# A change to a kernel

A Trainium2 kernel in raw Bass. Each change is traced through the code before it is run; then its result is given, and at the end why.

## The inputs

From the reference program:

~~~python
D_MODEL = 1024
BATCH = 1
SEQ = 512
DEPTH = 1
SSD_EXPAND = 2
D_SSD = SSD_EXPAND * D_MODEL
SSD_HEADDIM = 64
SSD_HEADS = D_SSD // SSD_HEADDIM
SSD_GROUPS = 8
SSD_STATE = 128
SSD_CONV = 4
SSD_CHUNK = 128
D_XBC = D_SSD + 2 * SSD_GROUPS * SSD_STATE
POOL_WINDOWS = (2, 4, 8, 16)
POOL_GROUPS = len(POOL_WINDOWS)
D_POOL = D_MODEL
POOL_GDIM = D_POOL // POOL_GROUPS
N_BRANCHES = 2
SPLIT_OFFSETS = (D_SSD, D_SSD + D_XBC, D_SSD + D_XBC + SSD_HEADS, D_SSD + D_XBC + SSD_HEADS + D_POOL)
D_IN_PROJ = D_SSD + D_XBC + SSD_HEADS + D_POOL + N_BRANCHES * D_MODEL
N_EXPERTS = 64
TOP_K = 8
N_EXPERT_GROUPS = 8
EXPERTS_PER_GROUP = N_EXPERTS // N_EXPERT_GROUPS
TOPK_GROUPS = 4
D_EXPERT = 256
D_SHARED = 256
ROUTED_SCALE = 2.5
MOE_BLOCK = 128
N_ADA = 6
EPS = 1e-6
DEPTH_2 = 2
N_A = DEPTH_2 // 2
N_B = DEPTH_2 - N_A
PLE_DIM = 256
RWKV_HEAD = 64
RWKV_HEADS = D_MODEL // RWKV_HEAD
DECAY_LORA = 64
ICLR_LORA = 64
GN_EPS = 64e-5
DIFF_HEAD = 64
ROPE_DIMS = DIFF_HEAD // 4
def setup_inputs(seed=0):
    out = dict(first_inputs(seed))
    for name, value in second_inputs(seed + 1).items():
        if name != "x":
            out[name + "_2"] = value
    return out
def setup_inputs(seed=0):
    import zlib
    import numpy as np
    out = dict(_drawn_inputs(seed))
    spreads = {}
    factors = {'D_skip': 3.647,
     'ssd_norm_g': 2.738,
     'pool_scale': 2.736,
     'norm_post_2': 3.162,
     'a_lnx_g_2': 3.975,
     'a_lnx_b_2': 2.958,
     'kv_norm_2': 3.965,
     'b_subln_2': 7.096,
     'ple_norm_2': 3.332}
    for name, (base, spread) in spreads.items():
        noise = np.random.default_rng([zlib.crc32(name.encode()), seed]).standard_normal(out[name].shape)
        drawn = base * np.exp(spread * noise) if base else spread * noise
        out[name] = jnp.asarray(drawn.astype(out[name].dtype))
    for name, factor in factors.items():
        out[name] = (out[name] * factor).astype(out[name].dtype)
    return out
~~~

## The kernel

This version passes the check below. Parts that the changes do not touch are left out, as marked.

~~~python
import numpy as np
import concourse.bass as bass
from concourse import mybir
F32 = mybir.dt.float32
I32 = mybir.dt.int32
ALU = mybir.AluOpType
ACT = mybir.ActivationFunctionType
AX = mybir.AxisListType
ds = bass.ds
P, T, D, KD, NT = 128, 512, 1024, 8, 4
HEAD = 64
E_ALL, F_E = 64, 256
# ... lines 13 to 17 left out
class Signal:
    def __init__(self, nc, book, name, by=1, first=0):
        self.sem, self.book, self.name, self.by, self.n = nc.alloc_semaphore(name), book, name, by, 0
        self.known = book.setdefault(name, {})
        self.named = {}
    def tick(self, *key):
        self.n += self.by
        if key:
            assert key not in self.named, (self.name, key)
            self.named[key] = self.n
        return self.sem, self.by
    def at(self, *key):
        if key not in self.named and key not in self.known:
            self.book.setdefault("unknown", set()).add((self.name, key))
        return self.sem, self.named.get(key, self.known.get(key, 1))
    def now(self):
        return self.sem, self.n
    def all(self):
        return self.sem, self.known.get("all", 1)
# ... lines 37 to 40 left out
class Steps:
    def __init__(self, K, name):
        make = lambda e: K.new_signal(f"{name}_{e}", 1)
        self.pe, self.act, self.dve, self.pool = make("products"), make("activations"), make("vectors"), make("pool")
FIRST = 4096
class Turns(Signal):
    first = FIRST
    def at(self, key, i):
        return self.sem, self.first + self.named.get((key,), self.known.get((key,), self.by)) + i * self.known.get("all", self.by)
    def now(self, i):
        return self.sem, self.first + self.n + i * self.known.get("all", self.by)
class TurnSteps:
    def __init__(self, K):
        self.pe, self.act, self.dve = K.new_turns("turn_products", 1), K.new_turns("turn_activations", 1), K.new_turns("turn_vectors", 1)
SPANS = ((0, 128), (0, 96), (96, 128), (0, 64), (64, 128), (0, 32), (32, 64))
def const_table():
# ... lines 57 to 66 left out
    first = sum(x.shape[1] for x in parts)
# ... lines 68 to 117 left out
class Weights:
    N = 6
    def __init__(self, K):
        self.K, self.next = K, 0
        self.slots = [K.sb(f"weights{n}", [P, 2048]) for n in range(self.N)]
        self.arrived = [K.new_signal(f"weights{n}_arrived") for n in range(self.N)]
        self.last = K.book.setdefault("weights_last", {})
    def take(self, n):
        self.next += n
        return self.next - n
    def tile(self, i, rows, cols):
        return self.slots[i % self.N][:, 0:rows * cols].rearrange("p (k n) -> p k n", n=cols)
    def tick(self, i):
        return self.arrived[i % self.N].tick(i)
    def here(self, i):
        return self.arrived[i % self.N].at(i)
    def left(self, i, signal):
        self.last[i] = signal.name
        return signal.tick("w", i)
# ... lines 137 to 139 left out
class Kernel:
    def __init__(self, nc, book):
        self.nc, self.book, self.signals = nc, book, []
        self.psum = nc.alloc_psum_tensor("psum_all", [P, 8, 512], F32)
        self.held = [None] * 8
        self.W = Weights(self)
        self.consts = self.sb("const_cols", [P, CONST_SMALL])
        self.vec = self.sb("vector_cols", [P, VEC_COLS])
        self.h = self.sb("h", [P, KD, T])
        self.u = self.sb("u", [P, KD, T])
        self.sq_both = self.sb("sq", [P, 2 * T])
        self.sq = [self.sq_both[:, n * T:n * T + T] for n in range(2)]
        self.rstd = self.sb("rstd", [P, T])
        self.mod = self.sb("mod", [P, 48])
        self.c_act = self.sb("c_act", [P, KD])
        self.ada = [self.sb(f"ada_sums{n}", [P, 256]) for n in range(2)]
        self.stat = self.sb("stat", [P, 64])
        self.eps, self.logs, self.log_at = self.stat[:, 24:28], self.stat[:, 40:60], 0
        self.join_w2, self.join_gain = self.stat[:, 8:16], self.stat[:, 28:36]
        self.BIG = 28000
        self.big = self.sb("big", [P, self.BIG])
        self.big_at = 0
    def sb(self, name, shape, dt=F32):
# ... lines 163 to 169 left out
        s.first = first
# ... lines 171 to 174 left out
    def carve(self, *shape):
        n = int(np.prod(shape))
        a = self.big[:, self.big_at:self.big_at + n]
        self.big_at += n
        assert self.big_at <= self.BIG, self.big_at
        if len(shape) == 2:
            return a.rearrange("p (a b) -> p a b", b=shape[1])
        if len(shape) == 3:
            return a.rearrange("p (a b c) -> p a b c", b=shape[1], c=shape[2])
        return a
# ... lines 185 to 190 left out
    def bank(self, b, signal, *key):
        if self.held[b] is not None:
            s, k = self.held[b]
            self.nc.tensor.wait_ge(*s.at(*k))
        self.held[b] = signal, key
        return self.psum[:, b, :]
def load(K, i, view):
    if i >= K.W.N:
        K.nc.sync.wait_ge(*K.W.gone(i))
    K.nc.sync.dma_start(K.W.slots[i % K.W.N][:, 0:view.shape[-1]], view).then_inc(*K.W.tick(i))
def two_tiles(K, i, rows, n):
    return K.W.slots[i % K.W.N][:, 0:2 * rows * n].rearrange("p (a k n) -> p a k n", a=2, k=rows)
def products(pe, out, terms):
    for n, (lhsT, rhs) in enumerate(terms):
        last = pe.matmul(out, lhsT, rhs, start=n == 0, stop=n == len(terms) - 1)
    return last
def column_terms(w, j, src, rows=KD):
    return [(w[:, k, j * P:(j + 1) * P], src[:, k, :]) for k in range(rows)]
# ... lines 209 to 212 left out
def tile(a, t):
    return a[:, t * P:(t + 1) * P]
# ... lines 215 to 252 left out
    K.eps_here = q.dve.at("eps")
    act_rstd(K, q, "mix")
def dve_ada(K, q, s, i, after=None):
    dve, acc, w = K.nc.vector, K.ada[s % 2], K.W.tile(i, KD, 256)
    if after is not None:
        dve.wait_ge(*after)
    dve.wait_ge(*K.W.here(i))
    dve.tensor_scalar(acc[:, :], w[:, 0, :], K.c_act[:, 0:1], None, ALU.mult).then_inc(*q.dve.tick())
    for k in range(1, KD):
        dve.wait_ge(*q.dve.now())
        dve.scalar_tensor_tensor(acc[:, :], w[:, k, :], K.c_act[:, k:k + 1], acc[:, :], ALU.mult, ALU.add) \
            .then_inc(*(q.dve.tick() if k < KD - 1 else K.W.left(i, q.dve)))
def pe_ada(K, q, s, i, col):
    pe, acc = K.nc.tensor, K.ada[s % 2]
    pe.wait_ge(*q.dve.at("w", i))
    pe.matmul(K.psum[:, 6, col:col + 1], acc[:, 0:P], K.c("ones")[:, 0:1], start=True, stop=True)
    pe.matmul(K.psum[:, 6, col + 1:col + 2], acc[:, P:2 * P], K.c("ones")[:, 0:1], start=True, stop=True) \
        .then_inc(*q.pe.tick("ada", s))
# ... lines 271 to 275 left out
        at = 32 * (k % 4)
        ins = pe.matmul(K.psum[at:at + 32, b, 0:256], K.c_act[:, k:k + 1].to_broadcast([P, 32]), w[:, k, :],
                        start=k < 4, stop=k >= 4)
# ... lines 279 to 284 left out
    dve.tensor_scalar(K.ada[s % 2][:, :], K.psum[:, 4 + s % 2, 0:256], 1.0 / 32, None, ALU.mult).then_inc(*q.dve.tick("rows", s))
# ... lines 286 to 288 left out
    for half in range(2):
        ins = pe.matmul(K.psum[:, 6, 2 * s + half:2 * s + half + 1], acc[:, half * P:half * P + P], K.c("ones")[:, 0:1],
                        start=True, stop=True)
# ... lines 292 to 337 left out
class Ssd:
    def __init__(self, K):
        self.y = K.carve(16, T)
        self.headq, self.cdb = K.carve(4, NT, 32), K.carve(NT, 32)
        self.Dsk = K.carve(32)
        self.pre = [K.carve(T + 3) for _ in range(2)]
        self.post = [K.carve(4, T) for _ in range(2)]
        self.zs = [K.carve(NT, 256) for _ in range(2)]
        self.xs_tok, self.xdt, self.xdec = K.carve(NT, 256), K.carve(NT, 256), K.carve(NT, 256)
        self.B_tok, self.CB, self.prev = K.carve(NT, P), K.carve(NT, P), K.carve(NT, 256)
        self.ss, self.nss = K.carve(NT), K.carve(NT)
        at = K.big_at
        self.W, self.cs_all = K.carve(4, NT, P), K.carve(4, T)
        self.ytok, self.t1 = K.carve(NT, 256), K.carve(NT, 256)
        self.rows = K.big[0:32, at:at + 12 * T].rearrange("p (a b) -> p a b", b=T)
        self.scan = self.CB.rearrange("p a b -> p (a b)")
# ... lines 354 to 362 left out
        ins = pe.matmul(K.psum[0:32, 4, :], wt[:, k, :], K.u[:, k, :], start=k == 0, stop=k == KD - 1)
# ... lines 364 to 394 left out
    A = K.stat[0:32, 18:19]
# ... lines 396 to 478 left out
def ssd_pe(K, X, q, it, w0, q_pool, w_pool):
# ... lines 480 to 512 left out
    if b >= 0:
        pe.wait_ge(*q.dve.at("prev", b, 3))
        pe.wait_ge(*q.dve.at("W", b))
        for i in range(2):
# ... lines 517 to 524 left out
            ins.then_inc(*q.pe.tick("Y", b, i))
    if f < 8:
        pe_conv_column(K, X, q, f, 3, w0)
        wz = K.W.tile(w0 + 3 * f + 2, KD, 256)
        pe.wait_ge(*K.W.here(w0 + 3 * f + 2))
        for i in range(2):
# ... lines 531 to 534 left out
            ins.then_inc(*(q.pe.tick("Z", f, 0) if i == 0 else K.W.left(w0 + 3 * f + 2, q.pe)))
# ... lines 536 to 545 left out
def act_pre(K, X, q, g, j, w0):
# ... lines 547 to 551 left out
    act.activation(X.pre[n % 2][:, 3:3 + T], K.psum[:, j % 2, :], ACT.Copy).then_inc(*q.act.tick("pre", g, j))
# ... lines 553 to 556 left out
def ssd_act(K, X, q, qd, it, w0):
    act, b, f = K.nc.scalar, it, it + 1
    merge = lambda a: a.rearrange("p a b -> p (a b)")
    if b >= 0:
# ... lines 561 to 567 left out
        act.activation(merge(X.B_tok), K.psum[:, 6, :], ACT.Copy).then_inc(*q.act.tick("btok", b))
# ... lines 569 to 585 left out
        act.activation(X.nss, X.ss, ACT.Ln, scale=1.0 / 256, bias=K.eps[:, 0:1]).then_inc(*q.act.tick())
        act.wait_ge(*q.act.now())
        act.activation(X.nss, X.nss, ACT.Exp, scale=-0.5).then_inc(*q.act.tick("rstd", b))
    if f < 8:
        zs = X.zs[f % 2]
        act_silu(K, X, q, f, 3)
        for i in range(2):
            act.wait_ge(*(q.pe.at("Z", f, 0) if i == 0 else q.pe.at("w", w0 + 3 * f + 2)))
# ... lines 594 to 610 left out
def ssd_dve(K, X, q, it):
# ... lines 612 to 651 left out
    if b >= 0:
        merge = lambda a: a.rearrange("p a b -> p (a b)")
        for i in range(2):
            two = slice(2 * i, 2 * i + 2)
            dve.wait_ge(*q.pe.at("Y", b, i))
# ... lines 657 to 660 left out
            dve.tensor_tensor(merge(X.t1[:, two, :]), merge(X.t1[:, two, :]), K.psum[:, 6 + i, :], ALU.add) \
# ... lines 662 to 667 left out
        dve.tensor_tensor(X.ytok, X.ytok, X.t1, ALU.add).then_inc(*q.dve.tick())
# ... lines 669 to 671 left out
        dve.wait_ge(*q.dve.now())
        dve.tensor_tensor(X.t1, X.ytok, X.ytok, ALU.mult).then_inc(*q.dve.tick())
        dve.wait_ge(*q.dve.now())
        dve.tensor_reduce(X.ss, X.t1, AX.X, ALU.add).then_inc(*q.dve.tick("ss", b))
        dve.wait_ge(*q.act.at("rstd", b))
        dve.tensor_tensor(X.ytok, X.ytok, X.nss.unsqueeze(2).to_broadcast([P, NT, 256]), ALU.mult) \
            .then_inc(*q.dve.tick("y", b))
    if f < 8:
        dve_conv(K, X, q, f, 3)
# ... lines 681 to 692 stand in the diff
        load(K, w0 + 2 * gi + 1, A["t_pool"][gi])
PROJECT_BANK, MIX_BANK = (2, 0, 4, 2), (6, 0, 4, 6)
def pool_project_pe(K, q, gi, w0):
    pe, w = K.nc.tensor, K.W.tile(w0 + 2 * gi, KD, 256)
    pe.wait_ge(*K.W.here(w0 + 2 * gi))
    for j in range(2):
        b = PROJECT_BANK[gi] + j
        K.bank(b, q.act, "x", gi, j)
        products(pe, K.psum[:, b, :], column_terms(w, j, K.u)) \
            .then_inc(*(q.pe.tick("x", gi, 0) if j == 0 else K.W.left(w0 + 2 * gi, q.pe)))
def pool_pe(K, X, q, w0):
# ... lines 704 to 706 left out
    for gi in range(4):
        w = K.W.tile(w0 + 2 * gi + 1, 2, 256)
        pe.wait_ge(*K.W.here(w0 + 2 * gi + 1))
        for j in range(2):
# ... lines 711 to 713 left out
            products(pe, K.psum[:, b, :], column_terms(w, j, X.pooled[gi % 2], 2)) \
                .then_inc(*(q.pe.tick("mixed", gi, 0) if j == 0 else K.W.left(w0 + 2 * gi + 1, q.pe)))
def pool_act(K, A, X, q, before, w0):
    act = K.nc.scalar
    for s in (before.pe, before.act, before.dve):
        act.wait_ge(*s.all())
    for n, win in enumerate(X.WINDOWS):
        at = CONST_COLS[f"inv{win}"][0]
# ... lines 722 to 729 left out
    def scale_mixed(gi):
        for j in range(2):
            act.wait_ge(*(q.pe.at("mixed", gi, 0) if j == 0 else q.pe.at("w", w0 + 2 * gi + 1)))
            act.activation(X.mixed[:, 2 * gi + j, :], K.psum[:, MIX_BANK[gi] + j, :], ACT.Copy,
                           scale=K.col("pool_scale", 2 * gi + j)).then_inc(*q.act.tick("mixed", gi, j))
# ... lines 735 to 738 left out
def pool_dve(K, X, q, before, w0):
    dve, PAD = K.nc.vector, X.PAD
    for s in (before.pe, before.act, before.dve):
        dve.wait_ge(*s.all())
    for a in X.xp[0] + X.xp[1] + X.sums:
        dve.memset(a[:, 0:PAD], 0.0).then_inc(*q.dve.tick())
    for gi, win in enumerate(X.WINDOWS):
        for j in range(2):
# ... lines 747 to 753 left out
                    .then_inc(*q.dve.tick())
                cur, step, n = nxt, 2 * step, n + 1
            other = X.sums[n % 2]
            dve.wait_ge(*q.dve.now())
            if j == 0:
                dve.wait_ge(*K.inv_in.at(3))
            dve.tensor_tensor(other[:, PAD:], cur[:, PAD:], X.inv[gi], ALU.mult).then_inc(*q.dve.tick())
            dve.wait_ge(*q.dve.now())
            if gi >= 2 and j == 0:
# ... lines 763 to 817 stand in the diff
    for i in range(4):
        load(K, w0 + i, A["t_out"][i])
def residual_pe(K, X, q, before, w0):
    pe = K.nc.tensor
    pe.wait_ge(*before.dve.at("merged", KD - 1))
    for j in range(KD):
        w = w0 + j // 2
        if j % 2 == 0:
            pe.wait_ge(*K.W.here(w))
        K.bank(j % 4, q.dve, "h", j)
        products(pe, K.psum[:, j % 4, :], column_terms(K.W.tile(w, KD, 256), j % 2, X.merged)) \
            .then_inc(*(q.pe.tick("out", j) if j % 2 == 0 else K.W.left(w, q.pe)))
# ... lines 830 to 873 left out
class Moe:
    TURN, AHEAD, RING, LEAD = 12, 8, 12, 6
    def __init__(self, K):
# ... lines 877 to 884 left out
        self.count, self.extra, self.upto, self.base, self.hot, self.hot2, self.one = (K.carve(E_ALL) for _ in range(7))
        self.minus, self.num, self.gx, self.wx = K.carve(1), K.carve(8), K.carve(NT), K.carve(NT)
        self.key, self.better, self.swap, self.order = K.carve(2), K.carve(E_ALL), K.carve(E_ALL), K.carve(E_ALL)
# ... lines 888 to 901 left out
    def part(self, r, n, rows, cols):
        return self.ring[LOAD_OF[r, n] % self.RING][:, 0:rows * cols].rearrange("p (k n) -> p k n", n=cols)
# ... lines 904 to 909 left out
def moe_sp(K, A, X, q, w0):
# ... lines 911 to 914 left out
    for t in range(NT):
        sp.wait_ge(*q.act.at("row", t, 1))
        sp.dma_start(K.u_rows[t * P:(t + 1) * P, :], X.x_rows[t]).then_inc(*K.u_stored.tick(t))
# ... lines 918 to 928 left out
        for half in range(2):
# ... lines 930 to 933 left out
def router_pe(K, X, q, qu, w):
    pe, wt = K.nc.tensor, K.W.tile(w, KD, E_ALL)
    pe.wait_ge(*K.W.here(w))
# ... lines 937 to 939 left out
        ins = pe.matmul(K.psum[half(k % 2), 5, :], wt[:, k, :], K.u[:, k, :], start=k < 2, stop=k >= KD - 2)
    ins.then_inc(*K.W.left(w, q.pe))
# ... lines 942 to 944 left out
        ins = pe.matmul(K.psum[:, 4, t * E_ALL:(t + 1) * E_ALL], tile(K.sq[0], t), K.c("eye64"), start=True, stop=True)
    ins.then_inc(*q.pe.tick("score"))
def router_act(K, A, X, q, before, w):
    act = K.nc.scalar
    for s in (before.pe, before.act, before.dve):
        act.wait_ge(*s.all())
    act.dma_start(X.bias, A["router_bias"][0].partition_broadcast(P)).then_inc(*K.bias_in.tick("all_in"))
    act.wait_ge(*q.pe.at("w", w))
    act.activation(K.sq[0], K.psum[:, 5, :], ACT.Copy).then_inc(*q.act.tick("score halves"))
# ... lines 954 to 957 left out
        for half in range(2):
# ... lines 959 to 961 left out
def router_dve(K, X, q, before):
    dve, G = K.nc.vector, 8
    ts, tt = dve.tensor_scalar, dve.tensor_tensor
    merge = lambda a: a.rearrange("p a b -> p (a b)")
    for s in (before.pe, before.act, before.dve):
        dve.wait_ge(*s.all())
# ... lines 968 to 974 left out
    tt(X.choice, X.score, X.bias.unsqueeze(1).to_broadcast([P, NT, E_ALL]), ALU.add).then_inc(*q.dve.tick())
# ... lines 976 to 980 left out
    tt(merge(X.gs), X.top[:, :, 0], X.top[:, :, 1], ALU.add).then_inc(*q.dve.tick())
# ... lines 982 to 984 left out
    for t in range(NT):
        tt(X.cmp1[:, t], other[:, t], this[:, t], ALU.is_gt).then_inc(*q.dve.tick())
        tt(X.cmp2[:, t], other[:, t], this[:, t], ALU.is_equal).then_inc(*q.dve.tick())
    dve.wait_ge(*q.dve.now())
    for t in range(NT):
        tt(X.cmp2[:, t], X.cmp2[:, t], K.c("before8").rearrange("p (j i) -> p j i", i=G), ALU.mult).then_inc(*q.dve.tick())
    dve.wait_ge(*q.dve.now())
    tt(X.cmp1, X.cmp1, X.cmp2, ALU.add).then_inc(*q.dve.tick())
# ... lines 993 to 997 left out
    ts(X.pen, X.gm, 1.0, 1e30, ALU.subtract, ALU.mult).then_inc(*q.dve.tick())
    e8 = lambda a: a.rearrange("p t (g e) -> p (t g) e", e=8)
    wide = lambda a: merge(a).unsqueeze(2).to_broadcast([P, NT * G, 8])
    tt(e8(X.masked), e8(X.choice), wide(X.gm), ALU.mult).then_inc(*q.dve.tick())
    dve.wait_ge(*q.dve.now())
    tt(e8(X.masked), e8(X.masked), wide(X.pen), ALU.add).then_inc(*q.dve.tick())
# ... lines 1004 to 1060 left out
        ins = pe.matmul(K.psum[:, 5, t * E_ALL:(t + 1) * E_ALL], tile(X.chosenT, t), X.swap[e], start=True, stop=True)
    ins.then_inc(*q.pe.tick("mine"))
    for t in range(NT):
        ins = pe.matmul(K.psum[:, 6, t * E_ALL:(t + 1) * E_ALL], tile(X.scoreT, t), X.swap[e], start=True, stop=True)
# ... lines 1065 to 1083 left out
def places_dve(K, X, q):
    dve = K.nc.vector
    ts, tt = dve.tensor_scalar, dve.tensor_tensor
# ... lines 1087 to 1093 left out
def extra_places_dve(K, X, q):
    dve = K.nc.vector
    ts, tt = dve.tensor_scalar, dve.tensor_tensor
# ... lines 1097 to 1124 left out
    for i, (r, first, start, end) in enumerate(parts):
# ... lines 1126 to 1136 left out
    dve, info, rows, parts = K.nc.vector, X.info[b % X.TURN], K.rows[b % X.TURN], BLOCKS[b]
# ... lines 1138 to 1140 left out
    dve.tensor_copy(info[:, 0:2 + len(parts)], K.psum[:, 7, 0:2 + len(parts)]).then_inc(*q.dve.tick("rows", b))
    dve.wait_ge(*q.dve.now())
    dve.scalar_tensor_tensor(info[:, 6:7], info[:, 1:2], X.minus, info[:, 0:1], ALU.mult, ALU.add).then_inc(*q.dve.tick())
    for i, (_, _, start, end) in enumerate(parts[1:]):
# ... lines 1145 to 1148 left out
        for i, (_, _, start, end) in enumerate(parts):
# ... lines 1150 to 1168 left out
    for half in range(2):
# ... lines 1170 to 1176 left out
    for half in range(2):
# ... lines 1178 to 1182 left out
    for r, _, start, end in BLOCKS[b]:
# ... lines 1184 to 1186 left out
    pe, xT, bank = K.nc.tensor, X.xT[b % 2], b % 2
# ... lines 1188 to 1190 left out
        for r, _, _, _ in BLOCKS[b]:
# ... lines 1192 to 1225 left out
    for r, _, _, _ in BLOCKS[b]:
        pe.wait_ge(*part_here(K, r, 2))
    for half in range(2):
# ... lines 1229 to 1255 left out
    pool, y, rows, parts = K.nc.gpsimd, X.y[e % len(X.y)], K.rows[e % X.TURN], BLOCKS[e]
# ... lines 1257 to 1266 left out
    pool.indirect_dma_start(K.total_rows, bass.IndirectOffsetOnAxis(ap=rows[:, n:n + 1], axis=0), y, None,
                            bounds_check=T - 1, oob_is_err=False, compute_op=ALU.add).then_inc(*K.added.tick(e))
    for i in range(1, len(parts)):
        pool.wait_ge(*(K.added_other.now() if K.added_other.n else K.cleared.at("all_in")))
        pool.indirect_dma_start(K.other_rows, bass.IndirectOffsetOnAxis(ap=rows[:, 2 + i:3 + i], axis=0), y, None,
                                bounds_check=T - 1, oob_is_err=False, compute_op=ALU.add) \
# ... lines 1273 to 1275 left out
def moe_pe(K, X, q, qu, w0):
    pe = K.nc.tensor
    wg, wu, wd = K.W.tile(w0 + 1, KD, F_E), K.W.tile(w0 + 2, KD, F_E), K.W.tile(w0 + 3, 2, D)
# ... lines 1279 to 1300 left out
        for half in range(2):
# ... lines 1302 to 1329 left out
        for half in range(2):
# ... lines 1331 to 1396 left out
def extra_dve_choose(K, X, q, i):
    dve = K.nc.vector
    ts, tt = dve.tensor_scalar, dve.tensor_tensor
# ... lines 1400 to 1423 left out
    dve, info, rows = K.nc.vector, X.info[0], K.rows[0]
# ... lines 1425 to 1442 left out
def extra_pe(K, X, q, i):
    pe, x, xT, s = K.nc.tensor, X.x_rows[0], X.xT[0], K.W.slots
    tiles = lambda n, rows, cols: s[n][:, 0:rows * cols].rearrange("p (k n) -> p k n", n=cols)
# ... lines 1446 to 1448 left out
    for half in range(2):
# ... lines 1450 to 1462 left out
    for half in range(2):
        ins = products(pe, K.psum[:, 2 + half, :],
                       [(X.hidT[0][:, j, :], tiles(2, 2, D)[:, j, half * 512:half * 512 + 512]) for j in range(2)])
# ... lines 1466 to 1468 left out
    for half in range(2):
# ... lines 1470 to 1477 left out
    pool, rows = K.nc.gpsimd, K.rows[0]
    pool.wait_ge(*q.dve.at("rows", i))
    pool.sem_inc(K.waits_alone, 1)
    pool.indirect_dma_start(X.x_rows[0], None, K.u_rows, bass.IndirectOffsetOnAxis(ap=rows[:, 0:1], axis=0)) \
# ... lines 1482 to 1486 left out
    pool.indirect_dma_start(K.total_rows, bass.IndirectOffsetOnAxis(ap=rows[:, 1:2], axis=0), X.y[0], None,
                            compute_op=ALU.add).then_inc(*K.turn_added.tick("added"))
# ... lines 1489 to 1528 left out
    pe, rows = K.nc.tensor, slice(32 * (k % 4), 32 * (k % 4) + 32)
# ... lines 1530 to 1599 left out
class Inputs:
    def __init__(self, K):
        first = K.carve(KD, T)
        self.out = [K.carve(T) for _ in range(4)]
        self.dx = K.carve(KD, T)
        second, third = K.carve(KD, T), K.carve(KD, T)
        self.mix = {R_: second, K_: third, W_: first, A_: second, V_: third, G_: first}
        self.small = K.carve(T)
# ... lines 1608 to 1623 left out
        ins = pe.matmul(K.psum[:, j % 4, :], K.W.tile(w, KD, 256)[:, k, j % 2 * P:(j % 2 + 1) * P], X.mix[c][:, k, :],
                        start=k == 0, stop=k == KD - 1)
# ... lines 1626 to 1635 left out
    for first in (0, 4):
# ... lines 1637 to 1700 left out
    at = CONST_COLS["scan64"][0]
# ... lines 1702 to 1712 left out
def inputs_dve(K, X, q, before, w0):
# ... lines 1714 to 1721 left out
    def mixed(c, k):
# ... lines 1723 to 1750 left out
class Pairs:
    def __init__(self, K):
        blocks = lambda: K.carve(8, HEAD)
        two = lambda: [blocks() for _ in range(2)]
        self.nU, self.yt = two(), two()
        self.yf, self.dv, self.gs = K.carve(T), K.carve(T), K.carve(T)
        assert K.big_at <= GATE_COLS
        K.big_at = GATE_COLS + STORE_COLS
        self.ins, self.gate = [K.carve(5, T) for _ in range(2)], [K.carve(T) for _ in range(2)]
        self.scan, self.one_minus = K.carve(T), K.carve(KD)
        self.L, self.Em, self.Ep, self.En, self.kk, self.kk2, self.rl, self.k2 = (K.carve(T) for _ in range(8))
        self.be, self.ka, self.TaT = K.carve(T), K.carve(T), K.carve(T)
        self.alrh = [K.carve(NT, 2, P) for _ in range(2)]
        self.rkr = [K.carve(T) for _ in range(3)]
        self.alt, self.Wv, self.WX = blocks(), blocks(), blocks()
        self.vt, self.kat, self.bet = two(), two(), two()
        self.St, self.SP = K.carve(HEAD), K.carve(HEAD)
        self.ends = [K.carve(T // HEAD) for _ in range(2)]
        slots = [K.W.slots[(K.W.next + EARLY_LOADS + n) % K.W.N] for n in range(3)]
        spare = [s[:, T * i:T * (i + 1)].rearrange("p (b n) -> p b n", n=HEAD) for s in slots for i in range(4)]
        self.M, self.MT, self.N, self.NT, self.X, self.O16, self.O32, self.ak = spare[0:8]
        self.qb, self.qk = spare[8:10], spare[10:12]
# ... lines 1773 to 1961 left out
    pe, rows = K.nc.tensor, half(c % 2)
# ... lines 1963 to 1970 left out
        ins = pe.matmul(K.psum[rows, 4 + h, HEAD:P], al_rh(X, p, c)[half(h), 1, :], X.St[half(h), :], start=True, stop=True)
# ... lines 1972 to 2326 left out
def mask_dve(K, X, q, p, name, key, dst, mask, part=None):
    dve, b = K.nc.vector, MIDDLE_BANK[name]
    dve.wait_ge(*q.pe.at(name, p))
    if part is None:
        src = K.psum[:, b:b + 2, 0:NT * HEAD].rearrange("p h (t n) -> p h t n", n=HEAD)
    else:
        src = K.psum[:, b:b + 2, :].rearrange("p h (t n) -> p h t n", n=P)[:, :, :, HEAD * part:HEAD * (part + 1)]
# ... lines 2334 to 2659 left out
class After:
    def __init__(self, K):
        self.out = K.carve(KD, T)
        self.pT = K.carve(2, T)
        self.sig = [K.carve(T) for _ in range(2)]
class EarlyOut:
    def __init__(self, K, q, w0, src, row_ready, banks):
        self.K, self.q, self.w0, self.src, self.row_ready, self.banks, self.made = K, q, w0, src, row_ready, banks, 0
# ... lines 2668 to 2684 left out
    def bank(self, j):
        return self.banks[j] if j < len(self.banks) else j % min(len(self.banks), 4)
# ... lines 2687 to 2694 left out
def after_pe(K, X, q, early, w0, more):
    pe, summed = K.nc.tensor, 0
    early.rest_pe()
    for j in range(len(early.banks), KD):
# ... lines 2699 to 2702 left out
        products(pe, K.psum[:, b, :], column_terms(K.W.tile(w, KD, 256), j % 2, early.src)) \
# ... lines 2704 to 2785 left out
class Attention:
    def __init__(self, K):
        self.o = K.carve(KD, T)
        self.hk = K.carve(KD, T)
        self.cos, self.sin = K.carve(T), K.carve(T)
        self.lq, self.lam = K.carve(4, HEAD), K.carve(8)
        self.q, self.k, self.v, self.gate = ([K.carve(T) for _ in range(2)] for _ in range(4))
        self.turned, self.of, self.sq = K.carve(T), K.carve(T), K.carve(T)
        self.probs = [K.carve(T) for _ in range(4)]
        self.pT = [K.carve(T) for _ in range(2)]
        self.st = K.carve(4, 2, 4)
# ... lines 2797 to 2871 left out
def attention_pe(K, X, q, s, w0, early):
# ... lines 2873 to 2923 left out
    if front:
        values_pe(K, X, q, f, wk[:, 1], (2, 3)).then_inc(*K.W.left(w0 + 2 * f + 1, q.pe))
# ... lines 2926 to 2933 left out
def turn_probs_act(K, X, q, h, qb):
    act, n = K.nc.scalar, (qb + 1) * P
    act.wait_ge(*q.pe.at("pT", h, qb))
    act.activation(X.pT[qb % 2][:, 0:n], K.psum[:, 5, 0:n], ACT.Copy).then_inc(*q.act.tick("pT", h, qb))
# ... lines 2938 to 2947 left out
def attention_act(K, A, X, q, s, w0):
# ... lines 2949 to 2954 left out
    if front:
        act.wait_ge(*q.pe.at("q", f))
        act.activation(X.q[f % 2], K.psum[:, 6, :], ACT.Copy, scale=HEAD ** -0.5).then_inc(*q.act.tick("q", f))
# ... lines 2958 to 2962 left out
    if front:
        act.wait_ge(*q.pe.at("k", f))
        act.activation(X.k[f % 2], K.psum[:, 7, :], ACT.Copy).then_inc(*q.act.tick("k", f))
# ... lines 2966 to 2968 left out
    if front:
# ... lines 2970 to 2972 left out
        act.activation(X.gate[f % 2], K.psum[:, 7, :], ACT.Silu).then_inc(*q.act.tick("gate", f))
# ... lines 2974 to 2976 left out
    if front:
        act.wait_ge(*q.pe.at("w", w0 + 2 * f + 1))
        act.activation(X.v[f % 2], K.psum[:, 7, :], ACT.Copy).then_inc(*q.act.tick("v", f))
# ... lines 2980 to 3040 left out
def attention_start_act(K, A, X, q, before):
    act = K.nc.scalar
    for s in (before.pe, before.act, before.dve):
        act.wait_ge(*s.all())
# ... lines 3045 to 3051 left out
def attention_start_dve(K, X, q, before):
    dve = K.nc.vector
    for s in (before.pe, before.act, before.dve):
        dve.wait_ge(*s.all())
# ... lines 3056 to 3065 left out
    dve.tensor_tensor(lam[:, 2:3], lam[:, 1:2], lam[:, 0:1], ALU.subtract).then_inc(*q.dve.tick())
    dve.wait_ge(*q.dve.now())
    dve.tensor_scalar(lam[:, 2:3], lam[:, 2:3], LAM_INIT, None, ALU.subtract).then_inc(*q.dve.tick())
# ... lines 3069 to 3071 left out
def first_mixer(K, A):
    q0, qd, q1, q2, q3, q4 = (Steps(K, n) for n in "start decay ssd pool comb mixed".split())
# ... lines 3074 to 3081 left out
    wd, w, w_pool = K.W.take(1), K.W.take(24), K.W.take(8)
    load(K, wd, A["t_dt"][0])
# ... lines 3084 to 3088 left out
    for it in range(-1, 8):
        ssd_pe(K, X, q1, it, w, q2, w_pool)
        ssd_act(K, X, q1, qd, it, w)
        ssd_dve(K, X, q1, it)
        if it < 0:
            decay_pe_late(K, X, qd)
            decay_dve_late(K, X, qd)
            K.nc.vector.wait_ge(*qd.dve.now())
    K.big_at = 16 * T
    Y = X.y
    X = Pooling(K)
    pool_sp(K, A, w_pool)
# ... lines 3101 to 3111 stand in the diff
    residual_dve(K, q4, q3, w)
    residual_act(K, q4)
    return q4
def experts(K, A, before):
    q, qx = Steps(K, "moe"), TurnSteps(K)
    K.big_at = 0
    X, w = Moe(K), K.W.take(4)
    moe_sp(K, A, X, q, w)
    moe_pe(K, X, q, before, w)
    moe_act(K, A, X, q, before, w)
# ... lines 3122 to 3125 left out
    w_inputs = K.W.take(INPUT_LOADS)
# ... lines 3127 to 3131 left out
def recurrence(K, A, before, w):
# ... lines 3133 to 3153 left out
    for s in (qp.pe, qp.act, qp.dve):
        K.nc.sync.wait_ge(*s.all())
# ... lines 3156 to 3182 left out
def build_program(nc, A, out, book):
# ... lines 3184 to 3201 left out
    K.u_rows = nc.dram_tensor("u_rows", [T, D], F32, kind="Internal").ap()
# ... lines 3203 to 3222 left out
def kernel(**inputs):
    import concourse.bacc as bacc
    from concourse.bass_utils import run_bass_kernel_spmd
    a32 = {name: np.asarray(value, np.float32) for name, value in inputs.items()}
    def tiles(w, cols):
        k, n = w.shape
        return w.reshape(k // P, P, n // cols, cols).transpose(2, 1, 0, 3).reshape(n // cols, P, -1)
    def pairs(w1, w2):
        return np.concatenate([tiles(w1, P), tiles(w2, P)], axis=2)
    def experts(gate, up, down):
        one = lambda a, b, c: np.concatenate([tiles(a, F_E)[0], tiles(b, F_E)[0], tiles(c, D)[0]], axis=1)
        return np.concatenate([one(*e) for e in zip(gate, up, down)])
    w_in = a32["w_in"][0]
    columns = []
    for name, n in VECTORS:
        a = a32[name].reshape(-1)
        columns.append(np.pad(a, (0, n * P - a.size)).reshape(n, P).T)
    by_channel = lambda a: a.reshape(T, -1, P).transpose(2, 1, 0)
    arrays = {
        "vectors": np.concatenate(columns, axis=1), "shape_consts": CONSTS, "x_t": by_channel(a32["x"][0]),
        "p_t": np.stack([by_channel(a32["p_2"][n, 0]) for n in range(2)]),
        "t_ada": tiles(a32["w_ada"][0], 256), "t_z": tiles(w_in[:, 0:2048], 256), "t_x": tiles(w_in[:, 2048:4096], 256),
# ... lines 3245 to 3251 stand in the diff
        "t_rkvg": np.concatenate([tiles(w, 256) for w in a32["a_w_in_2"][0]]),
        "t_small": np.concatenate([tiles(a32[n][0], HEAD) for n in ("a_w1_2", "a_a1_2")]),
        "t_a_out": tiles(a32["a_w_out_2"][0], 256), "t_b_out": tiles(a32["b_w_out_2"][0], 256),
        "t_ple": np.concatenate([tiles(w, D) for w in a32["ple_w_2"]]),
        "t_ple_gate": np.concatenate([tiles(w, 256) for w in a32["ple_gate_2"]]),
        "t_qg": pairs(a32["b_w_in_2"][0][:, 0:D], a32["b_w_in_2"][0][:, D:2 * D]),
        "t_kv": pairs(a32["kv_w_2"][:, 0:D], a32["kv_w_2"][:, D:2 * D]),
    }
    for name in ("D_skip", "router_bias", "a_w2_2", "a_a2_2", "b_lambda_2"):
        arrays[f"in_{name}"] = a32[name]
    arrays = {name: np.ascontiguousarray(a) for name, a in arrays.items()}
    book = {}
    for turn in range(2):
        nc = bacc.Bacc("TRN2", target_bir_lowering=False, num_devices=1)
        A = {name.removeprefix("in_"): nc.dram_tensor(name, a.shape, F32, kind="ExternalInput").ap()
# ... lines 3267 to 3271 left out
~~~

## The check

Each version is built for the chip and then run in the instruction-level simulator with its race detector on. The run must end, and the outputs must be finite and agree with the reference within bounds. A version can fail by a data race, a semaphore race, a deadlock, NaN or inf, wrong values, a read of memory that it has not written, or a refusal by the build. The simulator fills memory that was never written with NaN and refuses most reads of bytes that still belong to an earlier tile.

## Change 1, to the kernel above

~~~diff
--- before.py
+++ after.py
@@ -681,12 +681,13 @@
 class Pooling:
     WINDOWS, PAD = (2, 4, 8, 16), 16
     def __init__(self, K):
+        self.mixed, self.merged = K.carve(KD, T), K.carve(KD, T)
+        self.gate = [[K.carve(T) for _ in range(2)] for _ in range(2)]
+        self.spare_at = K.big_at
         self.inv = [K.carve(T) for _ in range(4)]
         self.xp = [[K.carve(self.PAD + T) for _ in range(2)] for _ in range(2)]
         self.sums = [K.carve(self.PAD + T) for _ in range(2)]
         self.pooled = [K.carve(2, T) for _ in range(2)]
-        self.mixed, self.merged = K.carve(KD, T), K.carve(KD, T)
-        self.gate = [[K.carve(T) for _ in range(2)] for _ in range(2)]
 def pool_sp(K, A, w0):
     for gi in range(4):
         load(K, w0 + 2 * gi, A["t_xp"][gi])
@@ -763,55 +764,219 @@
                 dve.wait_ge(*q.pe.at("w", w0 + 2 * gi - 3))
             dve.tensor_tensor(X.pooled[gi % 2][:, j, :], other[:, PAD:], x[:, PAD:], ALU.subtract) \
                 .then_inc(*q.dve.tick("pooled", gi, j))
-def combine_sp(K, A, w0):
-    for j in range(KD):
-        w = w0 + 5 * j
-        load(K, w, A["t_gates"][j])
-        load(K, w + 1, A["t_br_ssd"][j])
-        load(K, w + 2, A["t_br_pool"][j])
-        for n in range(2):
-            load(K, w + 3 + n, A["t_ada"][8 + 2 * j + n])
-def combine_pe(K, Y, X, q, before, w0):
+HALF = T // 2
+class Rows:
+    def __init__(self, src, extra):
+        n = src.shape[1] // 2
+        self.a11, self.a21, self.a12, self.a22 = src[:, 0:n, 0:HALF], src[:, 0:n, HALF:T], src[:, n:2 * n, 0:HALF], src[:, n:2 * n, HALF:T]
+        self.s1, self.s2, self.s4 = (extra[:, i * n * HALF:(i + 1) * n * HALF].rearrange("p (k t) -> p k t", t=HALF) for i in range(3))
+        self.s3 = self.a21
+class Columns:
+    def __init__(self, b1, b2, extra):
+        n = b1.shape[1] // 2
+        self.b11, self.b21, self.b12, self.b22 = b1[:, 0:n, :], b1[:, n:2 * n, :], b2[:, 0:n, :], b2[:, n:2 * n, :]
+        self.t1, self.t2, self.t4 = (extra[:, i * n * P:(i + 1) * n * P].rearrange("p (k m) -> p k m", m=P) for i in range(3))
+        self.t3 = self.b12
+class Seven:
+    def __init__(self, K, banks):
+        a, b, c = banks
+        self.r1 = K.psum[:, a, 0:HALF]
+        self.r4, self.r6 = K.psum[:, b, 0:HALF], K.psum[:, b, HALF:T]
+        self.r7, self.r5 = K.psum[:, c, 0:HALF], K.psum[:, c, HALF:T]
+def rows_dve(K, q, key, R):
+    tt = K.nc.vector.tensor_tensor
+    tt(R.s1, R.a21, R.a22, ALU.add).then_inc(*q.dve.tick())
+    K.nc.vector.wait_ge(*q.dve.now())
+    tt(R.s2, R.s1, R.a11, ALU.subtract).then_inc(*q.dve.tick())
+    K.nc.vector.wait_ge(*q.dve.now())
+    tt(R.s4, R.a12, R.s2, ALU.subtract).then_inc(*q.dve.tick())
+    tt(R.s3, R.a11, R.a21, ALU.subtract).then_inc(*q.dve.tick("rows", key))
+def columns_dve(K, q, n, B):
+    tt = K.nc.vector.tensor_tensor
+    tt(B.t1, B.b12, B.b11, ALU.subtract).then_inc(*q.dve.tick())
+    K.nc.vector.wait_ge(*q.dve.now())
+    tt(B.t2, B.b22, B.t1, ALU.subtract).then_inc(*q.dve.tick())
+    tt(B.t3, B.b22, B.b12, ALU.subtract).then_inc(*q.dve.tick())
+    K.nc.vector.wait_ge(*q.dve.now())
+    tt(B.t4, B.b21, B.t2, ALU.subtract).then_inc(*q.dve.tick("columns", n))
+def part(pe, out, w, x, first=True):
+    n = w.shape[1]
+    for k in range(n):
+        ins = pe.matmul(out, w[:, k, :], x[:, k, :], start=first and k == 0, stop=k == n - 1, skip_group_check=not first)
+    return ins
+def seven_pe(K, q, n, R, rows_event, B, Z):
+    pe = K.nc.tensor
+    part(pe, Z.r1, B.b11, R.a11).then_inc(*q.pe.tick("P1", n))
+    pe.wait_ge(*q.dve.at("columns", n))
+    part(pe, Z.r4, B.t4, R.a22)
+    pe.wait_ge(*rows_event)
+    part(pe, Z.r7, B.t3, R.s3)
+    part(pe, Z.r5, B.t1, R.s1).then_inc(*q.pe.tick("P5", n))
+    part(pe, Z.r6, B.t2, R.s2).then_inc(*q.pe.tick("P6", n))
+    pe.wait_ge(*q.act.at("p1", n))
+    part(pe, Z.r1, B.b21, R.a12, False).then_inc(*q.pe.tick("P2", n))
+    pe.wait_ge(*q.act.at("p5", n))
+    return part(pe, Z.r5, B.b22, R.s4, False)
+def seven_act(K, X, q, n, Z):
+    act = K.nc.scalar
+    act.wait_ge(*q.pe.at("P1", n))
+    if n:
+        act.wait_ge(*q.dve.at("g", n - 1))
+    act.activation(X.p1, Z.r1, ACT.Copy).then_inc(*q.act.tick("p1", n))
+    act.wait_ge(*q.pe.at("P5", n))
+    if n:
+        act.wait_ge(*q.dve.at("pool" if (n - 1) % 3 == 2 else "c22", n - 1))
+    act.activation(X.p5, Z.r5, ACT.Copy).then_inc(*q.act.tick("p5", n))
+def seven_dve(K, X, q, n, Z, done, c21, c22, c12):
+    dve, tt = K.nc.vector, K.nc.vector.tensor_tensor
+    dve.wait_ge(*q.act.at("p1", n))
+    dve.wait_ge(*q.pe.at("P6", n))
+    tt(X.g, Z.r6, X.p1, ALU.add).then_inc(*q.dve.tick("g", n))
+    dve.wait_ge(*q.dve.now())
+    dve.wait_ge(*done)
+    tt(X.h, Z.r7, X.g, ALU.add).then_inc(*q.dve.tick())
+    dve.wait_ge(*q.dve.now())
+    dve.wait_ge(*q.act.at("p5", n))
+    tt(c22, X.h, X.p5, ALU.add).then_inc(*q.dve.tick("c22", n))
+    tt(c21, Z.r4, X.h, ALU.add).then_inc(*q.dve.tick("c21", n))
+    tt(c12, Z.r5, X.g, ALU.add).then_inc(*q.dve.tick("c12", n))
+class Combine:
+    PER, POOL_AT = 9, 8
+    GATE_AT, SSD_AT, ADA_AT = (0, 4), (1, 5), (2, 3, 6, 7)
+    UNITS = 12
+    def __init__(self, K, X, w0):
+        self.K, self.w0, self.merged, self.mixed, self.gate = K, w0, X.merged, X.mixed, X.gate
+        K.big_at = X.spare_at
+        self.u_rows = Rows(K.u, K.carve(3 * 4 * HALF))
+        self.columns = [K.carve(3 * 4 * P) for _ in range(2)]
+        self.mixed_rows = Rows(X.mixed, K.carve(3 * 4 * HALF))
+        self.p1, self.p5, self.g, self.h = (K.sq_both[:, i * HALF:(i + 1) * HALF] for i in range(4))
+        self.sets = [Seven(K, (0, 1, 2)), Seven(K, (3, 4, 5))]
+    def load_of(self, n):
+        return self.w0 + self.PER * (n // 3) + (0, 4, 8)[n % 3]
+    def unit(self, n):
+        K, i = self.K, self.load_of(n)
+        if n % 3 == 2:
+            w = K.W.tile(i, KD, 256)
+            b1, b2 = w[:, :, 0:P], w[:, :, P:2 * P]
+        else:
+            w = two_tiles(K, i, KD, P)
+            b1, b2 = w[:, 0], w[:, 1]
+        return Columns(b1, b2, self.columns[n % 2])
+def combine_sp(K, A, C):
+    for jj in range(4):
+        w = C.w0 + C.PER * jj
+        for half in range(2):
+            load(K, w + C.GATE_AT[half], A["t_gates"][2 * jj + half])
+            load(K, w + C.SSD_AT[half], A["t_br_ssd"][2 * jj + half])
+            for n in range(2):
+                load(K, w + C.ADA_AT[2 * half + n], A["t_ada"][8 + 4 * jj + 2 * half + n])
+        load(K, w + C.POOL_AT, A["t_br_pool"][jj])
+def combine_unit_pe(K, C, q, n):
+    pe, i = K.nc.tensor, C.load_of(n)
+    if n < 2:
+        for b in ((0, 1, 2), (3, 4, 5))[n]:
+            K.bank(b, q.dve, "merged", KD - 1)
+    else:
+        pe.wait_ge(*q.dve.at("c12", n - 2))
+        if (n - 2) % 3 == 2:
+            pe.wait_ge(*q.dve.at("pool", n - 2))
+        else:
+            pe.wait_ge(*q.act.at("c11", n - 2))
+    pe.wait_ge(*K.W.here(i))
+    rows, key = (C.mixed_rows, "mixed") if n % 3 == 2 else (C.u_rows, "u")
+    seven_pe(K, q, n, rows, q.dve.at("rows", key), C.unit(n), C.sets[n % 2]).then_inc(*K.W.left(i, q.pe))
+def combine_ssd_pe(K, Y, C, q, j):
+    pe, i = K.nc.tensor, C.w0 + C.PER * (j // 2) + C.SSD_AT[j % 2]
+    pe.wait_ge(*K.W.here(i))
+    K.bank(7, q.dve, "ssd", j)
+    products(pe, K.psum[:, 7, :], column_terms(K.W.tile(i, 16, P), 0, Y, 16)).then_inc(*K.W.left(i, q.pe))
+def combine_pe(K, Y, C, q, before):
     pe = K.nc.tensor
     K.bank(6, q.dve, "mod")
-    for j in range(KD):
-        w = w0 + 5 * j
-        wg = two_tiles(K, w, KD, P)
-        for i in range(2):
-            pe.wait_ge(*K.W.here(w))
-            K.bank(i, q.act, "gate", j, i)
-            products(pe, K.psum[:, i, :], column_terms(wg[:, i], 0, K.u)) \
-                .then_inc(*(q.pe.tick("gate", j) if i == 0 else K.W.left(w, q.pe)))
-        if j == 0:
-            pe.wait_ge(*before.act.all())
-        pe.wait_ge(*K.W.here(w + 1))
-        K.bank(2, q.dve, "ssd", j)
-        products(pe, K.psum[:, 2, :], column_terms(K.W.tile(w + 1, 16, P), 0, Y, 16)).then_inc(*K.W.left(w + 1, q.pe))
-        pe.wait_ge(*K.W.here(w + 2))
-        K.bank(3, q.dve, "pool", j)
-        products(pe, K.psum[:, 3, :], column_terms(K.W.tile(w + 2, KD, P), 0, X.mixed)).then_inc(*K.W.left(w + 2, q.pe))
-        for n in range(2):
-            pe_ada(K, q, 8 + 2 * j + n, w + 3 + n, 2 * (2 * j + n))
-def combine_act(K, X, q, w0):
-    act = K.nc.scalar
-    for j in range(KD):
-        for i in range(2):
-            if j >= 2 and i == 0:
-                act.wait_ge(*q.dve.at("merged", j - 2))
-            act.wait_ge(*(q.pe.at("gate", j) if i == 0 else q.pe.at("w", w0 + 5 * j)))
-            act.activation(X.gate[j % 2][i], K.psum[:, i, :], ACT.Sigmoid).then_inc(*q.act.tick("gate", j, i))
-def combine_dve(K, X, q, w0):
-    dve = K.nc.vector
-    for j in range(KD):
-        w, gate = w0 + 5 * j, X.gate[j % 2]
-        for n in range(2):
-            dve_ada(K, q, 8 + 2 * j + n, w + 3 + n, q.pe.at("ada", 6 + 2 * j + n) if j else None)
+    for jj in range(4):
+        w = C.w0 + C.PER * jj
+        for half in range(2):
+            combine_unit_pe(K, C, q, 3 * jj + half)
+            if jj == 0 and half == 0:
+                pe.wait_ge(*before.act.all())
+            combine_ssd_pe(K, Y, C, q, 2 * jj + half)
+            if half == 1:
+                combine_unit_pe(K, C, q, 3 * jj + 2)
+            for n in range(2):
+                s = 4 * jj + 2 * half + n
+                pe_ada(K, q, 8 + s, w + C.ADA_AT[2 * half + n], 2 * s)
+def combine_act(K, C, q):
+    act = K.nc.scalar
+    for n in range(C.UNITS):
+        Z = C.sets[n % 2]
+        seven_act(K, C, q, n, Z)
+        if n % 3 == 2:
+            continue
+        j = 2 * (n // 3) + n % 3
+        gate = C.gate[j % 2]
+        act.wait_ge(*q.pe.at("P2", n))
+        if j >= 2:
+            act.wait_ge(*q.dve.at("merged", j - 2))
+        act.activation(gate[0][:, 0:HALF], Z.r1, ACT.Sigmoid).then_inc(*q.act.tick("c11", n))
+        act.wait_ge(*q.dve.at("c21", n))
+        act.activation(gate[0][:, HALF:T], gate[0][:, HALF:T], ACT.Sigmoid).then_inc(*q.act.tick("gate", j, 0))
+        act.wait_ge(*q.dve.at("c12", n))
+        act.activation(gate[1], gate[1], ACT.Sigmoid).then_inc(*q.act.tick("gate", j, 1))
+def combine_columns_dve(K, C, q, n):
+    dve = K.nc.vector
+    dve.wait_ge(*K.W.here(C.load_of(n)))
+    if n >= 2:
+        dve.wait_ge(*q.pe.at("w", C.load_of(n - 2)))
+    columns_dve(K, q, n, C.unit(n))
+def combine_gate_dve(K, C, q, n):
+    j = 2 * (n // 3) + n % 3
+    gate = C.gate[j % 2]
+    seven_dve(K, C, q, n, C.sets[n % 2], q.pe.at("w", C.load_of(n)), gate[0][:, HALF:T], gate[1][:, HALF:T], gate[1][:, 0:HALF])
+def combine_ssd_dve(K, C, q, j):
+    dve, gate = K.nc.vector, C.gate[j % 2][0]
+    dve.wait_ge(*q.act.at("gate", j, 0))
+    dve.wait_ge(*q.pe.at("w", C.w0 + C.PER * (j // 2) + C.SSD_AT[j % 2]))
+    dve.tensor_tensor(gate, gate, K.psum[:, 7, :], ALU.mult).then_inc(*q.dve.tick("ssd", j))
+def combine_pool_dve(K, C, q, n):
+    dve, Z, jj = K.nc.vector, C.sets[n % 2], n // 3
+    seven_dve(K, C, q, n, Z, q.pe.at("w", C.load_of(n)), C.h, C.p5, C.g)
+    for j, lo, hi in ((2 * jj, Z.r1, C.h), (2 * jj + 1, C.g, C.p5)):
+        gate = C.gate[j % 2]
         dve.wait_ge(*q.act.at("gate", j, 1))
-        for i, name in enumerate(("ssd", "pool")):
-            dve.wait_ge(*q.pe.at("w", w + 1 + i))
-            dve.tensor_tensor(gate[i], gate[i], K.psum[:, 2 + i, :], ALU.mult).then_inc(*q.dve.tick(name, j))
         dve.wait_ge(*q.dve.now())
-        dve.tensor_tensor(X.merged[:, j, :], gate[0], gate[1], ALU.add).then_inc(*q.dve.tick("merged", j))
+        for part_of, src in ((slice(0, HALF), lo), (slice(HALF, T), hi)):
+            dve.tensor_tensor(gate[1][:, part_of], gate[1][:, part_of], src, ALU.mult) \
+                .then_inc(*(q.dve.tick("pool", n) if (j % 2, part_of.start) == (1, HALF) else q.dve.tick()))
+    for j in (2 * jj, 2 * jj + 1):
+        dve.wait_ge(*q.dve.now())
+        dve.tensor_tensor(C.merged[:, j, :], C.gate[j % 2][0], C.gate[j % 2][1], ALU.add).then_inc(*q.dve.tick("merged", j))
+def combine_dve(K, C, q, before, w_pool):
+    dve = K.nc.vector
+    def ada(s):
+        dve_ada(K, q, 8 + s, C.w0 + C.PER * (s // 4) + C.ADA_AT[s % 4], q.pe.at("ada", 6 + s) if s else None)
+    combine_columns_dve(K, C, q, 0)
+    dve.wait_ge(*before.pe.at("w", w_pool + 6))
+    rows_dve(K, q, "u", C.u_rows)
+    dve.wait_ge(*before.pe.at("w", w_pool + 7))
+    for jj in range(4):
+        n = 3 * jj
+        combine_columns_dve(K, C, q, n + 1)
+        if jj == 0:
+            dve.wait_ge(*before.act.all())
+            rows_dve(K, q, "mixed", C.mixed_rows)
+        ada(4 * jj)
+        ada(4 * jj + 1)
+        combine_gate_dve(K, C, q, n)
+        ada(4 * jj + 2)
+        combine_ssd_dve(K, C, q, 2 * jj)
+        combine_columns_dve(K, C, q, n + 2)
+        ada(4 * jj + 3)
+        combine_gate_dve(K, C, q, n + 1)
+        if jj < 3:
+            combine_columns_dve(K, C, q, n + 3)
+        combine_ssd_dve(K, C, q, 2 * jj + 1)
+        combine_pool_dve(K, C, q, n + 2)
     dve.wait_ge(*q.pe.at("ada", 23))
     dve.tensor_tensor(K.mod[:, 16:48], K.psum[:, 6, 0:32], K.col("b_ada", 16, 32), ALU.add).then_inc(*q.dve.tick("mod"))
 def residual_sp(K, A, w0):
@@ -3101,11 +3266,11 @@
     pool_pe(K, X, q2, w_pool)
     pool_act(K, A, X, q2, q1, w_pool)
     pool_dve(K, X, q2, q1, w_pool)
-    w = K.W.take(40)
-    combine_sp(K, A, w)
-    combine_pe(K, Y, X, q3, q2, w)
-    combine_act(K, X, q3, w)
-    combine_dve(K, X, q3, w)
+    C = Combine(K, X, K.W.take(36))
+    combine_sp(K, A, C)
+    combine_pe(K, Y, C, q3, q2)
+    combine_act(K, C, q3)
+    combine_dve(K, C, q3, q2, w_pool)
     w = K.W.take(4)
     residual_sp(K, A, w)
     residual_pe(K, X, q4, q3, w)
@@ -3245,7 +3410,7 @@
         "t_BC": pairs(w_in[:, 4096:5120], w_in[:, 5120:6144]), "t_dt": tiles(w_in[:, 6144:6176], 32),
         "t_xp": tiles(w_in[:, 6176:7200], 256), "t_gates": pairs(w_in[:, 7200:8224], w_in[:, 8224:9248]),
         "t_pool": np.concatenate([tiles(w, 256) for w in a32["pool_w"][0]]), "t_br_ssd": tiles(a32["w_br_ssd"][0], P),
-        "t_br_pool": tiles(a32["w_br_pool"][0], P), "t_out": tiles(a32["w_out"][0], 256),
+        "t_br_pool": tiles(a32["w_br_pool"][0], 256), "t_out": tiles(a32["w_out"][0], 256),
         "t_router": tiles(a32["w_router"][0], E_ALL),
         "t_shared": experts(a32["ws_gate"], a32["ws_up"], a32["ws_down"]),
         "t_experts": experts(a32["we_gate"][0], a32["we_up"][0], a32["we_down"][0]),
~~~

### Trace

1. The diff, hunk by hunk.
 - `Pooling`: `mixed`, `merged` and `gate` are carved first; `spare_at` marks where `inv`, `xp`, `sums`, `pooled` begin.
 - Combine: the gate and pool-branch products become seven half-size products (`seven_pe`) in banks 0-2 and 3-5. The ssd branch uses bank 7, ada stays in bank 6. `K.u`, `X.mixed` and weight slots are partly overwritten in place; `sq_both` holds `p1,p5,g,h`. New keys: P1, P2, P5, P6, p1, p5, g, c11, c12, c21, c22, rows, columns.
 - `first_mixer`: `take(36)` replaces `take(40)`, and `C` is passed along.
 - Host: `t_br_pool` is tiled by 256.

2. Space. `Pooling` starts at 16*512 = 8192. mixed 8192-12288, merged 12288-16384, gate 16384-18432, so `spare_at` = 18432. Then inv to 20480, xp to 22592, sums to 23648, pooled to 25696. `Combine` resets there: u extra 18432-21504, columns[0] to 23040, columns[1] to 24576, mixed extra to 27648. The assert against 28000 holds.

3. Does an overlay destroy pool data in use? columns[0] covers only xp and sums, whose last readers are earlier DVE instructions; the `q.dve.now()` waits of the last pool chain cover those that `t1` overwrites, and the wait after `t1` covers those under `t2` and `t4`. The Trainium skill's same-engine warning is about read-after-write. columns[1] and mixed extra touch pooled, which PE reads. `dve.wait_ge(*before.pe.at("w", w_pool + 7))` precedes both and closes it. The last pool DVE write is pooled[1], 24672-25696, outside columns[0] and u extra.

4. Is `K.u` changed too early? `rows_dve` follows the wait on `w_pool + 6`, the gi=3 projection. Inside it `s1` is awaited before `s2`, and `s2` before `s4`. `s3` overwrites `a21`, whose earlier reader `s1` has completed. PE reads only `a11`, `a22` and `a12` unmodified. Mixed rows wait for `before.act.all()`, after every `mixed` tick. PE's first mixed unit comes after ssd(0), itself behind that wait.

5. Algebra. S1=A21+A22, S2=S1-A11, S4=A12-S2, S3=A11-A21; T1=B12-B11, T2=B22-T1, T3=B22-B12, and t4=B21-T2 is the negated Winograd term. g=P1+P6, h=g+P7, c22=h+P5, c21=h+r4 (sign absorbed), c12=g+P5+P3, r1=P1+P2. These are the Winograd results. The first token half of block 1 is r1, the second is c21; block 2 is c12, c22. The gate slices and the pool tuple `(2*jj, r1, h)`, `(2*jj+1, g, p5)` agree. The 256-wide host tile supplies blocks 2jj and 2jj+1.

6. Does a start flag destroy an open sum? The Trainium skill's PSUM page says `first_mm` clears bits, not data, for the whole bank. Bank b: r4 finishes, then r6 starts; r4 receives no further addition. Bank c: r7 finishes, then r5 starts, and P3 adds to r5 with its bits set. r1 is alone in bank a. P2 is awaited behind `p1`, P3 behind `p5`.

7. Bank conflicts. ACT reads r1 after P1 while PE is in b and c. It reads r5 after P5 while PE goes to r6 in b, then r1. PE returns to c only after p5. DVE reads r6 after P6; PE never returns to b in that unit. r7, r4 and r5 are read after `done`, the last product. ACT's c11 reads bank a while DVE reads b or c. Reuse by unit n waits for c12(n-2) and c11 or pool(n-2), covering all readers. Bank 7 alternates through `ssd`; residual banks wait for merged 7.

8. Scratch reuse. ACT's p1(n) waits g(n-1); p5(n) waits c22(n-1), or pool(n-1) after a pool unit. In the pool unit `c22` reads h, then `c21` writes h with no wait between. This is a read followed by a write in order on the strict-FIFO DVE, and `c21` itself reads the `h` that it overwrites; the value is right. Each pool multiplication follows `dve.wait_ge(*q.dve.now())`, as does each merge. Between units `dve_ada` waits on `q.dve.now()`, closing older DVE writes.

9. Slots, six of them. Loads 0-8 per jj are issued in index order. Load 6 needs load 0 left (unit 0), load 7 needs ssd 1, load 8 needs ada 2, and load 9 needs ada 3. At jj=0 DVE runs columns 0,1, ada 0,1, gate 0, ada 2, ssd 0, columns 2, ada 3, gate 1, columns 3. PE runs unit 0, ssd 0, ada 0,1, unit 1, ssd 1, unit 2, ada 2,3. Of the DVE steps, ssd 1 waits only for ssd 0, earlier than gate 1. Unit 2 waits for c12(0) and c11(0). columns 3 needs load 9, released by ada 1.
 Middle trip jj=1: columns 4 needs load 13, released by load 7 (ada 3); ada(4) needs `("ada",10)`, which PE issues after unit 2. Last trip: unit 11 ends with merged 6 and 7, and `columns` n+3 is guarded by jj < 3. No cycle.

10. The ada wait: `q.pe.at("ada", 6 + s) if s else None`. For s=1 this asks for `("ada", 7)`, but `q3` ticks only 8 to 23. The old code gave None for both first calls. `at` records it in `unknown` and returns 1. A wait for 1 on the comb products is met by P1(0), which needs load 0, `a11` and ACT's earlier pool reads of bank 6 and banks 0 to 2, so nothing hangs. ada[1]'s former reader is the start phase, long finished. For s=2, `("ada", 8)` is right. Whether the build rejects a leftover `unknown` is in lines left out (3203 to 3222 or 3267 to 3271), so that remains a real but unprinted risk.

11. In-place weights: `t3` overwrites b12 after `t1` was awaited. PE reads b11 meanwhile, which is untouched, and reads t3 only after `columns`. Slot reload waits for PE's `left`, which follows all reads. The columns buffer reuse waits for the PE of unit n-2.

12. Weighing. Arithmetic, banks, slots and overlays close. The riskiest new access is columns[1] and mixed extra over `pooled`, closed by the wait on `w_pool + 7`. The unmatched key `("ada", 7)` is the one defect on the page. By the printed `at` it degrades to a harmless wait for 1; only an unseen assertion would turn it into a build refusal. The forecast is a pass, with that reservation.

Verdict before the run: it passes the check (chance of passing: 64 in 100).

### Result

The version passed the check. It also gave the right result on a Trainium2 chip.

## Why change 1 passed

A near version failed with a data race:

~~~text
PsumBankConflict: PSUM bank conflict (core 0): Activation READ(psum_all) and the earlier PE WRITE(psum_all) both use PSUM bank 0, partitions 0-31, and nothing orders them: the earlier instruction is PE instruction #1101 and engine Activation is only synchronized with PE instructions through #1097.
Prior Instruction I-2965 :  PE Matmult out=[dt.float32@psum_all_set+256:[[4096, 128], [1, 256]]] in=[dt.float32@big_set+20224:[[28000, 128], [1, 256]], dt.float32@big_set+22400:[[28000, 128], [1, 128]]] start_tensor_calc=False stop_tensor_calc=True tile_size=(128, 128) tile_position=(0, 0)  update:S[comb_products]++1
[cut]
~~~

From that version to this one:

~~~diff
--- before.py
+++ after.py
@@ -781,7 +781,7 @@
     def __init__(self, K, banks):
         a, b, c = banks
-        self.r1, self.r6 = K.psum[:, a, 0:HALF], K.psum[:, a, HALF:T]
-        self.r4, self.r7 = K.psum[:, b, 0:HALF], K.psum[:, b, HALF:T]
-        self.r5 = K.psum[:, c, 0:HALF]
+        self.r1 = K.psum[:, a, 0:HALF]
+        self.r4, self.r6 = K.psum[:, b, 0:HALF], K.psum[:, b, HALF:T]
+        self.r7, self.r5 = K.psum[:, c, 0:HALF], K.psum[:, c, HALF:T]
 def rows_dve(K, q, key, R):
     tt = K.nc.vector.tensor_tensor
@@ -809,11 +809,11 @@
     part(pe, Z.r1, B.b11, R.a11).then_inc(*q.pe.tick("P1", n))
     pe.wait_ge(*q.dve.at("columns", n))
-    part(pe, Z.r4, B.t4, R.a22).then_inc(*q.pe.tick("P4", n))
+    part(pe, Z.r4, B.t4, R.a22)
+    pe.wait_ge(*rows_event)
+    part(pe, Z.r7, B.t3, R.s3)
+    part(pe, Z.r5, B.t1, R.s1).then_inc(*q.pe.tick("P5", n))
+    part(pe, Z.r6, B.t2, R.s2).then_inc(*q.pe.tick("P6", n))
     pe.wait_ge(*q.act.at("p1", n))
     part(pe, Z.r1, B.b21, R.a12, False).then_inc(*q.pe.tick("P2", n))
-    pe.wait_ge(*rows_event)
-    part(pe, Z.r5, B.t1, R.s1).then_inc(*q.pe.tick("P5", n))
-    part(pe, Z.r6, B.t2, R.s2).then_inc(*q.pe.tick("P6", n))
-    part(pe, Z.r7, B.t3, R.s3).then_inc(*q.pe.tick("P7", n))
     pe.wait_ge(*q.act.at("p5", n))
     return part(pe, Z.r5, B.b22, R.s4, False)
@@ -834,5 +834,5 @@
     tt(X.g, Z.r6, X.p1, ALU.add).then_inc(*q.dve.tick("g", n))
     dve.wait_ge(*q.dve.now())
-    dve.wait_ge(*q.pe.at("P7", n))
+    dve.wait_ge(*done)
     tt(X.h, Z.r7, X.g, ALU.add).then_inc(*q.dve.tick())
     dve.wait_ge(*q.dve.now())
@@ -840,5 +840,4 @@
     tt(c22, X.h, X.p5, ALU.add).then_inc(*q.dve.tick("c22", n))
     tt(c21, Z.r4, X.h, ALU.add).then_inc(*q.dve.tick("c21", n))
-    dve.wait_ge(*done)
     tt(c12, Z.r5, X.g, ALU.add).then_inc(*q.dve.tick("c12", n))
 class Combine:
~~~

The easiest place to break is ACT's `c11` read of `Z.r1`, whose own wait on the products is for `P2`. It holds because `self.r1 = K.psum[:, a, 0:HALF]` has bank a to itself and `P2` is the unit's last product there. `r6` now sits beside `r4` in bank b.

In the near version `r6` was `K.psum[:, a, HALF:T]`, and PE issued `P2`, then `P5`, then `P6`. The message's output, `psum_all_set+256` with 256 columns, is that `r6`. Its inputs at 20224 and 22400 are the last k-block of `s2` (19456 + 768) and of `t2` (22016 + 384), so #1101 ends `P6`. ACT was synchronized only through #1097, which fits the end of `P5`, four matmuls earlier, for which ACT waits before its `p5` copy. The ACT read is therefore likely the `c11` Sigmoid: different columns, same bank, nothing ordering it against `P6`.

The rule is in the message and in the Trainium skill's PSUM page: order engines by bank and quadrant, not by address.

The new issue order also counts. `r7` shares bank c with `r5`, but is issued before `P5`, so ACT's `p5` read cannot meet it. DVE reads `r7` only after `done`, behind the last write to bank c. Neither of these has a failing run (not run).

The trace in hindsight. The forecast was right. Step 7 decided it: it follows banks a, b and c through each reader, and closes the near version's risk; step 6 adds that `r1` is alone in bank a.
Step 9 is false in part. "load 7 needs ssd 1": load 7 reuses load 1, which is ssd 0. "load 8 needs ada 2": it reuses load 2, which is ada 0. "load 9 needs ada 3": it reuses load 3, which is ada 1, as the same step later says. The absence of a cycle stands.
Step 8 is false in its last sentence: no `dve_ada` runs between `combine_gate_dve(K, C, q, n + 1)` and `combine_pool_dve(K, C, q, n + 2)`. For `jj < 3` the wait there on `q.dve.now()` is in `columns_dve`, and on the last trip there is none. The order still holds: DVE writes `g` in the pool unit only after its wait on `p1`, which ACT issues after its wait on `c12` of the unit before, the last reader of the old `g`; and inside the unit DVE writes `g` and `h` before it reads them and waits on `q.dve.now()` in between.
Step 10 left a doubt resting on left-out lines. The pass settles it: the unmatched `("ada", 7)` is in the passing version, and the build did not refuse it. By the printed `at` it is a wait for 1, harmless here.

To carry over. When several partial products are packed into PSUM halves, list for each bank every engine's read and every later matmul into either half, and check for each pair that the read's wait covers the matmul or that the matmul waits for the read; disjoint columns do not separate two engines.
